# A change to a kernel

A Trainium2 kernel in raw Bass. Each change is traced through the code before it is run; then its result is given, and at the end why.

## The inputs

From the reference program:

~~~python
D_MODEL = 1024
BATCH = 1
SEQ = 1024
DEPTH = 2
DEC_BATCH = 8
DEC_SEQ = 16
PAST_LEN = 512
CHUNK = 64
Q_BLOCK = 128
N_A_LAYERS = DEPTH // 2
N_B_LAYERS = DEPTH - N_A_LAYERS
GLA_HEADS = 4
GLA_DK = D_MODEL // 2
GLA_DV = D_MODEL
GLA_DKH = GLA_DK // GLA_HEADS
GLA_DVH = GLA_DV // GLA_HEADS
GATE_RANK = 16
GATE_TAU = 16.0
A_IN = 2 * GLA_DK + 2 * GLA_DV + GATE_RANK
DIFF_HEADS = 8
DIFF_HD = D_MODEL // (2 * DIFF_HEADS)
DIFF_QK = DIFF_HEADS * 2 * DIFF_HD
DIFF_V = DIFF_HEADS * 2 * DIFF_HD
ROPE_DIMS = DIFF_HD // 4
ROPE_THETA = 500000.0
D_FF = 4 * D_MODEL
DEEPNORM_ALPHA = (2 * DEPTH) ** 0.25
DEEPNORM_BETA = (8 * DEPTH) ** -0.25
LN_EPS = 1e-5
RMS_EPS = 1e-5
kernel_name = 'yoco_gla_diffattn_stream_step'
_drawn_inputs = setup_inputs
def setup_inputs(seed: int = 0) -> dict:
    key = jax.random.key(seed)
    ks = jax.random.split(key, 19)
    def nrm(k, shape, scale):
        return jax.random.normal(k, shape, jnp.float32) * scale
    return {
        'x_prompt': nrm(ks[0], (BATCH, SEQ, D_MODEL), 1.0),
        'x_sample': nrm(ks[1], (DEC_BATCH, DEC_SEQ, D_MODEL), 1.0),
        'state_gla': nrm(ks[2], (N_A_LAYERS, DEC_BATCH, GLA_HEADS, GLA_DKH, GLA_DVH), 0.5),
        'cache_k': nrm(ks[3], (DEC_BATCH, PAST_LEN, DIFF_HEADS, 2, DIFF_HD), 1.0),
        'cache_v': nrm(ks[4], (DEC_BATCH, PAST_LEN, DIFF_HEADS, 2 * DIFF_HD), 1.0),
        'w_in_a': nrm(ks[5], (N_A_LAYERS, D_MODEL, A_IN), D_MODEL ** -0.5),
        'w_gate_up_a': nrm(ks[6], (N_A_LAYERS, GATE_RANK, GLA_DK), GATE_RANK ** -0.5),
        'b_gate_a': nrm(ks[7], (N_A_LAYERS, GLA_DK), 0.1),
        'g_norm_a': 1.0 + nrm(ks[8], (N_A_LAYERS, GLA_DVH), 0.01),
        'w_o_a': nrm(ks[9], (N_A_LAYERS, GLA_DV, D_MODEL), GLA_DV ** -0.5 * DEEPNORM_BETA),
        'w_kv': nrm(ks[10], (D_MODEL, DIFF_QK + DIFF_V), D_MODEL ** -0.5),
        'w_q_b': nrm(ks[11], (N_B_LAYERS, D_MODEL, DIFF_QK), D_MODEL ** -0.5),
        'lam_b': nrm(ks[12], (N_B_LAYERS, 4, DIFF_HD), 0.1),
        'g_norm_b': 1.0 + nrm(ks[13], (N_B_LAYERS, 2 * DIFF_HD), 0.01),
        'w_o_b': nrm(ks[14], (N_B_LAYERS, DIFF_V, D_MODEL), DIFF_V ** -0.5 * DEEPNORM_BETA),
        'w_up': nrm(ks[15], (DEPTH, D_MODEL, D_FF), D_MODEL ** -0.5),
        'w_down': nrm(ks[16], (DEPTH, D_FF, D_MODEL), D_FF ** -0.5 * DEEPNORM_BETA),
        'ln_g': 1.0 + nrm(ks[17], (DEPTH, 2, D_MODEL), 0.01),
        'ln_b': nrm(ks[18], (DEPTH, 2, D_MODEL), 0.01),
    }
def setup_inputs(seed=0):
    import zlib
    import numpy as np
    out = dict(_drawn_inputs(seed))
    spreads = {}
    factors = {'g_norm_a': 8.0, 'g_norm_b': 64.0, 'ln_g': 2.794, 'ln_b': 4.163}
    for name, (base, spread) in spreads.items():
        noise = np.random.default_rng([zlib.crc32(name.encode()), seed]).standard_normal(out[name].shape)
        drawn = base * np.exp(spread * noise) if base else spread * noise
        out[name] = __import__('jax').numpy.asarray(drawn.astype(out[name].dtype))
    for name, factor in factors.items():
        out[name] = (out[name] * factor).astype(out[name].dtype)
    return out
~~~

## The kernel

This version passes the check below. Parts that the changes do not touch are left out, as marked.

~~~python
from contextlib import ExitStack
import numpy as np
import concourse.bass as bass
from concourse import mybir
F32 = mybir.dt.float32
F32R = mybir.dt.float32r
ALU = mybir.AluOpType
ACT = mybir.ActivationFunctionType
AX = mybir.AxisListType
P = 128
D = 1024
KT = D // P
TILES = 9
PT = TILES - 1
TOK = TILES * P
GROUP = 3
NG = TILES // GROUP
# ... lines 18 to 20 left out
H_B, HD, VD = 8, 64, 128
STREAMS, SEQ_S = 8, 16
PAST = 512
FF = 4 * D
FC = 512
NFC = FF // FC
ROT = HD // 4 // 2
ALPHA = float(4 ** 0.25)
LAMBDA_INIT = 0.8 - 0.6 * float(np.exp(-0.3))
EPS = 1e-5
PASSES = ((0, 0), (0, 1), (1, 0))
# ... lines 32 to 67 left out
def encoder_step(nc, x_prompt, x_sample, state_gla, cache_k, cache_v, w_in, w_gate, b_gate, g_norm_a,
# ... lines 69 to 74 left out
    O_W = base
    O_RAW = O_W + 4 * 2 * 1024 * 4
    O_XT = O_RAW + 4 * 1024 * 4
    O_Q = O_XT + 2 * KT * TOK * 4
    O_V = O_Q + TILES * D * 4
    O_TMP = O_V + TILES * D * 4
    O_C = O_TMP + 11264
    wsplit = at("wsplit", O_W, [P, 4, 2, 1024], F32R)
# ... lines 83 to 88 left out
    X = at("x_res", O_Q, [P, TILES, D])
# ... lines 90 to 92 left out
    hT = at("hT", O_V, [P, 2, 4, TOK], F32R)
# ... lines 94 to 104 left out
    lng = at("lng", O_TMP, [P, 2, D])
# ... lines 106 to 118 left out
    gnb = at("gnb", O_TMP + 8192, [P, VD])
    lamt = at("lamt", O_TMP + 8704, [P, 4, HD])
# ... lines 121 to 127 left out
    kqS = at("kqS", O_RAW + 8192, [P, 2, D])
# ... lines 129 to 156 left out
    ms = stats[:, 112:120].rearrange("p (a b) -> p a b", a=4)
# ... lines 158 to 175 left out
    q_scr = nc.dram_tensor("q_scr", (TILES, P, D), F32, kind="Internal").ap()
    o_scr = nc.dram_tensor("o_scr", (TILES, P, D), F32, kind="Internal").ap()
    kv_dst = [[k_prompt[0].rearrange("(t p) h c d -> t p (h c d)", p=P)[t] for t in range(PT)]
# ... lines 179 to 185 left out
    ps = ctx.enter_context(nc.psum_tensor("ps", [P, 8, 512], F32))
# ... lines 187 to 195 left out
    lo_done = sem("lo_done")
    w_used = sem("w_used")
    t_full = sem("t_full")
    t_hi = sem("t_hi")
    t_free = sem("t_free")
    g_full = sem("g_full")
    g_free = sem("g_free")
# ... lines 203 to 247 left out
    lng_in = sem("lng_in")
# ... lines 249 to 251 left out
    ln_norm = sem("ln_norm")
    ln_gain = sem("ln_gain")
# ... lines 254 to 278 left out
    lam_in = sem("lam_in")
# ... lines 280 to 282 left out
    gnb_in = sem("gnb_in")
    o_out0 = sem("o_out0")
    o_out1 = sem("o_out1")
    S_in = sem("S_in")
# ... lines 287 to 313 left out
    up_done = sem("up_done")
# ... lines 315 to 321 left out
    TU_LOG = TU_Q + 8 * NG
    TU_O1 = TU_LOG + H_A * NG
# ... lines 324 to 327 left out
    TU_L[1] = TU_UP[0] + NFC * 4 * NG
# ... lines 329 to 333 left out
    GU_O = GU_R + 2 * TILES
    GU_MLP = [GU_O + 2 * TILES, 0]
    GU_KVQ = GU_MLP[0] + NFC * 2 * TILES
    GU_O2 = GU_KVQ + 6 * TILES
    GU_MLP[1] = GU_O2 + 2 * TILES
    G_QK, G_V, G_R, G_O = 0, 8, 16, 24
    G_MLP = [32, 0]
    G_KVQ = G_MLP[0] + 8 * NFC
    G_O2 = G_KVQ + 24
    G_MLP[1] = G_O2 + 8
    G_TOTAL = G_MLP[1] + 8 * NFC
# ... lines 345 to 347 left out
            return [(i % 2, range(i + 1), 6 * h + i // 2)]
        return [(0, range(4), 6 * h + i - 2), (1, range(4, i + 1), 6 * h + i - 2)]
    STEPS = H_B * PT
# ... lines 351 to 362 stand in the diff
        used = [0]
        def count():
            used[0] += 1
            return (w_used, used[0])
        def of_product(use):
            free.extend([count(), count(), count(), (g_full, use + TILES)])
        for use in (GU_V, GU_R, GU_O):
            of_product(use)
            of_product(use + TILES)
        for lay in range(2):
            first = {e[2]: e[0] + 1 for e in after_norm(lay) if e[1] == "up" and e[3] == NG - 1}
            for c in range(NFC):
# ... lines 375 to 386 stand in the diff
    def _(sp):
        def load(g, src, n):
            if g >= 4:
                sp.wait_ge(lo_done, g - 3)
            sp.dma_start(raw[:, g % 4, :].rearrange("p (k n) -> p k n", n=n),
                         src.rearrange("(k p) n -> p k n", p=P)).then_inc(raw_in[g % 4], 16)
        def load_p(g, w, u):
            for j in range(4):
                load(g + j, w[j * 256:(j + 1) * 256, u * 512:(u + 1) * 512], 512)
# ... lines 396 to 406 left out
        sp.dma_start(gna_g[:], g_norm_a[0:1, :].broadcast_to([P, DV])).then_inc(gna_in, 16)
# ... lines 408 to 410 left out
        sp.wait_ge(t_free, TU_Q)
        sp.dma_start(wgu[:], w_gate[0]).then_inc(wgu_in, 16)
        for u in range(2):
            load_p(G_V + 4 * u, w_in[0, :, 1024:2048], u)
# ... lines 415 to 424 left out
        sp.wait_ge(g_full, GU_O)
# ... lines 426 to 441 left out
        sp.wait_ge(g_free, GU_O)
        def norm_params(n):
            if n:
                sp.wait_ge(ln_done, TILES * n)
            for i, w in enumerate((ln_g, ln_b)):
                sp.dma_start(lng[:, i, :], w[n // 2, n % 2:n % 2 + 1, :].broadcast_to([P, D])).then_inc(lng_in, 16)
        def mlp_loads(lay, c):
# ... lines 449 to 453 left out
            for q in range(4):
                nh, kp = q // 2, q % 2
                load_at(g + 4 + q, q, row[kp * 256:(kp + 1) * 256, nh * 512:(nh + 1) * 512], 512)
        def load_at(g, slot, src, n):
            sp.wait_ge(lo_done, g - 3)
            sp.dma_start(raw[:, slot, :].rearrange("p (k n) -> p k n", n=n),
                         src.rearrange("(k p) n -> p k n", p=P)).then_inc(raw_in[slot], 16)
        sp.wait_ge(Ss_done, 2 * STREAMS)
        for t in range(TILES):
            sp.dma_start(X[:, t, :], x_scr[t]).then_inc(x_res_in, 16)
        sp.wait_ge(gated, TILES)
        norm_params(0)
        load_p(G_O + 4, w_o_a[0], 1)
        mlp_loads(0, 0)
        norm_params(1)
        for c in range(1, NFC):
            mlp_loads(0, c)
        def pair_in(i):
            h, mat, part = i // 4, i % 4 // 2, i % 2
            src = k_prompt[0].rearrange("(t p) h c d -> p t h c d", p=P)[:, :, h] if mat == 0 else \
                q_scr[0:PT].rearrange("t p (h c d) -> p t h c d", h=H_B, c=2)[:, :, h]
            if i >= 2:
                sp.wait_ge(p_full, 2 * i - 2)
            for dup in range(2):
                for t in range(4):
                    sp.dma_start(kqd[:, i % 2, t, :, dup, :], src[:, 4 * part + t]).then_inc(h_kq[i % 2], 16)
        n = 0
        for u in range(6):
            w, col = (w_kv, u * 512) if u < 4 else (w_q[0], (u - 4) * 512)
            load_p(G_KVQ + 4 * u, w[:, col:col + 512], 0)
            if u:
                for t in range(TILES):
                    sp.wait_ge(kv_done, n + 1)
# ... lines 487 to 507 stand in the diff
            sp.dma_start(vhead[:, h % 3], v_prompt[0].rearrange("(t p) h v -> p t h v", p=P)[:, :, h]).then_inc(h_v[h % 3], 16)
        def out_o(s):
            sp.wait_ge(ob_done, s + 1)
            h, i = s // PT, s % PT
            sp.dma_start(o_scr[i, :, h * P:(h + 1) * P], osb[:, s % 2, :]).then_inc(o_out[s % 2], 16)
# ... lines 513 to 524 stand in the diff
            sp.dma_start(Kc[:, b % 2], cache_k[b].rearrange("(t p) h c d -> p t (h c d)", p=P)).then_inc(kc_in[b % 2], 16)
        def cached_values_in(b):
            if b >= 2:
                sp.wait_ge(s2_pv, 2 * (b - 1))
            sp.dma_start(Vc[:, b % 2], cache_v[b].rearrange("(t p) h v -> p t (h v)", p=P)).then_inc(vc_in[b % 2], 16)
        for s in range(STEPS):
            if s % 2 == 0 and 7 + s // 2 < 4 * H_B:
# ... lines 532 to 537 stand in the diff
                keys_in(0)
            out_o(s)
        sp.wait_ge(o_full, STEPS)
        keys_in(1)
        sp.dma_start(vS[:], kv_dst[1][PT]).then_inc(vS_in, 16)
# ... lines 543 to 566 left out
        load_p(G_O2 + 4, w_o_b[0], 1)
        sp.wait_ge(t_free, TU_O2 + 2 * TILES)
# ... lines 569 to 571 left out
        for c in range(1, NFC):
            mlp_loads(1, c)
        for t in range(TILES):
            sp.wait_ge(ln_done, 3 * TILES + t + 1)
            sp.dma_start(y_dst[t], X[:, t, :]).then_inc(y_out, 16)
        sp.wait_ge(y_out, 16 * TILES)
    @block.gpsimd
    def _(pool):
        def split_lo(g):
            pool.wait_ge(hi_done, g + 1)
            nc.gpsimd.tensor_tensor(wsplit[:, g % 4, 1, :], raw[:, g % 4, :],
                                    wsplit[:, g % 4, 0, :].bitcast(F32), ALU.subtract).then_inc(lo_done, 1)
        def power(p):
            pool.wait_ge(o_ms, p + 1)
            nc.gpsimd.tensor_tensor(rs4[:, p % 4, :], ms[:, p % 4, :], cst[:, C_NH:C_NH + 2],
                                    ALU.pow).then_inc(o_rs, 1)
        pool.wait_ge(c_in, 16)
        for g in range(4):
            split_lo(g)
        pool.wait_ge(gl_hi, 1)
        nc.gpsimd.tensor_tensor(wgls[:, 1], wglr[:], wgls[:, 0].bitcast(F32), ALU.subtract).then_inc(gl_lo, 1)
        for g in range(4, G_O + 4):
# ... lines 594 to 632 stand in the diff
            ins = fn(*a)
            if done is None:
                pp[0] += 1
                ins.then_inc(att_small, 1)
                pool.wait_ge(att_small, pp[0])
            else:
                ins.then_inc(done, 1)
        tt, ts = nc.gpsimd.tensor_tensor, nc.gpsimd.tensor_scalar
        def balance(s):
# ... lines 642 to 644 left out
            small(tt, gf[:, r:r + 1], ls[:, r, 0:1], rl[:, r, 1:2], ALU.mult)
            small(tt, gf[:, r:r + 1], gf[:, r:r + 1], nlam, ALU.mult, done=g_done)
            small(tt, rq[:, r:r + 1], ls[:, r, 0:1], ls[:, r, 0:1], ALU.mult)
            small(ts, rq[:, r:r + 1], rq[:, r:r + 1], EPS, None, ALU.mult)
        def factor(s):
# ... lines 650 to 652 left out
            small(tt, of[:, r:r + 1], oms[:, r:r + 1], cst[:, C_NH:C_NH + 1], ALU.pow, done=f_done)
        pool.wait_ge(nl_done, 1)
        for s in range(STEPS + 2):
            if s < STEPS:
# ... lines 657 to 662 stand in the diff
        pool.wait_ge(S_z, 1)
        pool.wait_ge(ps_z, 1)
        pool.wait_ge(S_cp, 4)
        def queries(b):
            if b >= 2:
                pool.wait_ge(s2_full, 2 * (b - 1))
            for c in range(2):
                for hh in range(4):
                    col = 32 * hh + 16 * c
                    nc.gpsimd.tensor_copy(Qbd[c * HD:(c + 1) * HD, b % 2, hh::4, col:col + 16],
                                          QTs[c * HD:(c + 1) * HD, hh::4, b * 16:b * 16 + 16]).then_inc(S_qb, 1)
                pool.wait_ge(S_qb, 8 * b + 4 * (c + 1))
        def coefficient(w):
# ... lines 676 to 679 left out
            small(tt, coef[:, r:r + 1], coef[:, r:r + 1], sgl, ALU.mult, done=s2_co)
# ... lines 681 to 684 left out
        def sample_rstd(w):
            pool.wait_ge(s2_sq, w + 1)
            small(ts, ssS[:, w:w + 1], ssS[:, w:w + 1], EPS, None, ALU.add)
            small(tt, rsS[:, w:w + 1], ssS[:, w:w + 1], cst[:, C_NH:C_NH + 1], ALU.pow, done=s2_rs)
# ... lines 689 to 705 left out
    def _(act):
        def split_hi(g):
            act.wait_ge(raw_in[g % 4], 16 * (g // 4 + 1))
            if g >= 4:
                act.wait_ge(*QUARTER_FREE[g - 4])
            nc.scalar.activation(wsplit[:, g % 4, 0, :], raw[:, g % 4, :], ACT.Copy).then_inc(hi_done, 1)
# ... lines 712 to 748 left out
        for u in range(2):
            for grp in range(NG):
                for t in range(GROUP):
                    use = GU_R + n
                    act.wait_ge(g_full, use + 1)
# ... lines 754 to 785 left out
        act.wait_ge(qk_done, 3 * H_A * NG)
        act.wait_ge(g_full, GU_O)
# ... lines 788 to 813 left out
                                     ACT.Square, accum_out=ss[:, p % 4, k:k + 1]).then_inc(o_sq, 1)
        act.wait_ge(Ss_done, 2 * STREAMS)
        act.wait_ge(st_out, 16 * (1 + STREAMS))
# ... lines 817 to 828 stand in the diff
            act.wait_ge(up_sq, 96 * lay + k + 1)
            nc.scalar.activation(hT[:, 0, m, ng * GW:(ng + 1) * GW], hsq[:, k % 2, :], ACT.Copy).then_inc(up_h, 1)
        def residual_norm(lay, g):
            n = 2 * lay
            norm(n, 0)
# ... lines 834 to 842 stand in the diff
                        norm(n, 2)
                else:
                    hidden(lay, k, p, q)
                    k += 1
                    if q == NG - 1:
                        split_hi(G_MLP[lay] + 4 + p)
        def mlp(lay):
            g = G_MLP[lay]
            for c in range(NFC):
                if c:
                    for m in range(4):
                        for ng in range(NG):
                            k = 12 * c + 3 * m + ng
                            hidden(lay, k, m, ng)
                        split_hi(g + 8 * c + 4 + m)
# ... lines 858 to 879 stand in the diff
        def prepare(i):
            h, j = i // 8, i % 8
            act.wait_ge(p_full, i + 1)
# ... lines 883 to 888 left out
        def exponentials(s, c):
# ... lines 890 to 895 left out
            nc.scalar.activation(PR[:, s % 4, c, 0:w], ps[:, 2 * c:2 * c + 2, :].rearrange("p a n -> p (a n)")[:, 0:w],
                                 ACT.Exp, bias=nmx[:, s % 2, c:c + 1], scale=HD ** -0.5,
# ... lines 898 to 908 left out
        def out_square(s):
# ... lines 910 to 914 left out
            nc.scalar.activation(osq[:], ps[:, 7, 0:P], ACT.Square, scale=VD ** -0.5,
# ... lines 916 to 921 left out
        for s in range(-1, STEPS + 2):
# ... lines 923 to 926 left out
            if 0 <= s - 1 < STEPS:
                weights_out(s - 1)
            if s + 1 < STEPS:
# ... lines 930 to 935 stand in the diff
                act.wait_ge(ps_z, 1)
            else:
                act.wait_ge(s2_at, w - 1)
# ... lines 939 to 941 left out
            nc.scalar.activation(PS[:, w % 2, 0:512], ps[:, w % 2, :], ACT.Exp, bias=nmx[:, w % 2, 0:1],
                                 scale=HD ** -0.5, accum_out=ls[:, w % 2, 0:1]).then_inc(s2_ex, 1)
            nc.scalar.activation(PS[:, w % 2, 512 + 16 * b:528 + 16 * b], ps[:, 2, 0:16], ACT.Exp,
                                 bias=nmx[:, w % 2, 0:1], scale=HD ** -0.5,
# ... lines 946 to 952 left out
        def sample_square(w):
# ... lines 954 to 959 left out
            nc.scalar.activation(sqS[:], oW[:, w, :], ACT.Square, scale=VD ** -0.5,
# ... lines 961 to 982 left out
            for half in range(2):
                transposed_hi(TU_O2 + 2 * t + half, XTR[0], t, half)
        for j in range(4):
# ... lines 986 to 993 stand in the diff
        def t_bank(u):
            if u >= 2:
                pe.wait_ge(t_free, u - 1)
            return 6 + u % 2
        def transposes(u, src, t, half):
            b = t_bank(u)
            for k in range(4):
                last = nc.tensor.transpose(ps[:, b, k * P:(k + 1) * P],
                                           src[:, t, (4 * half + k) * P:(4 * half + k + 1) * P], ident)
            last.then_inc(t_full, 1)
        def quarter_cols(g, u, xt, ng, M=P, w=None):
            b = t_bank(u)
            for k in range(KT):
                for i, (a, c) in enumerate(PASSES):
                    st = wsplit[:, g % 4, a, k * P:(k + 1) * P] if w is None else w[:, a, k, :]
                    last = nc.tensor.matmul(ps[0:M, b, 0:GW], st, xt[:, c, k, ng * GW:(ng + 1) * GW],
                                            start=(k == 0 and i == 0), stop=(k == KT - 1 and i == 2))
            last.then_inc(t_full, 1)
        def product(g, use, xt, before=None):
            for grp in range(NG):
                for j in range(4):
                    if before:
                        before(4 * grp + j)
                    pe.wait_ge(lo_done, g + j + 1)
                    for t in range(GROUP):
                        u = use + grp * GROUP + t
                        if j == 0 and u >= 6:
                            pe.wait_ge(g_free, u - 5)
                        tok = (grp * GROUP + t) * P
# ... lines 1023 to 1028 left out
                        if j == 3:
                            last.then_inc(g_full, 1)
                    if grp == NG - 1 and j < 3:
                        last.then_inc(w_used, 1)
# ... lines 1033 to 1037 left out
        pe.wait_ge(t_free, TU_GL)
        pe.wait_ge(gl_lo, 1)
        for ng in range(NG):
            quarter_cols(0, TU_GL + ng, XTR[0], ng, M=16, w=wgls)
        for m in range(8):
            pe.wait_ge(lo_done, m + 1)
            for ng in range(NG):
                quarter_cols(m, TU_Q + 3 * m + ng, XTR[0], ng)
        def logits(v_step):
            def f(step):
# ... lines 1048 to 1050 left out
                h, ng = LOG_AT[step]
# ... lines 1052 to 1062 left out
        pe.wait_ge(g_free, GU_O)
        pe.wait_ge(t_free, TU_O1)
        pe.wait_ge(qk_done, 3 * H_A * NG)
# ... lines 1066 to 1105 left out
        tok = slice(PT * P, TOK)
# ... lines 1107 to 1139 left out
                    last = nc.tensor.matmul(ps[:, i % 4, k * DV:(k + 1) * DV], ktb[:, b, h * P:(h + 1) * P],
                                            vO[:, PT, h * DV:(h + 1) * DV], start=True, stop=True)
                last.then_inc(peS_kv, 1)
        for t in range(TILES):
# ... lines 1144 to 1173 stand in the diff
            quarter_cols(m, u, xt, ng)
        def product_norm(lay, g, use, xt_in, xt_out):
            seq = after_norm(lay)
            def first_group(step):
                if 8 <= step < 11:
                    for u, _, t, half in seq[2 * (step - 8):2 * (step - 8) + 2]:
                        if half == 0:
                            pe.wait_ge(ln_done, 2 * lay * TILES + t + 1)
                        transposes(u, X, t, half)
            product(g, use, xt_in)
            product(g + 4, use + TILES, xt_in, before=first_group)
            k = 0
            for u, kind, p, q in seq[2 * GROUP:]:
                if kind == "tr":
                    if q == 0:
# ... lines 1189 to 1196 stand in the diff
            for c in range(NFC):
                if c:
                    for m in range(4):
# ... lines 1200 to 1206 stand in the diff
        def next_group(step):
            if step % 4 == 0:
                grp = step // 4
                for t in range(grp * GROUP, (grp + 1) * GROUP):
                    pe.wait_ge(ln_done, TILES + t + 1)
                    for half in range(2):
                        transposes(TU_L[1] + 2 * t + half, X, t, half)
                pe.wait_ge(t_free, TU_L[1] + 2 * GROUP * (grp + 1))
        for u in range(6):
            product(G_KVQ + 4 * u, GU_KVQ + TILES * u, XTR[3], before=next_group if u == 0 else None)
        pe.wait_ge(g_free, GU_O2)
        pe.wait_ge(t_free, TU_O2)
# ... lines 1219 to 1279 left out
        pe.wait_ge(S_in, 32)
# ... lines 1281 to 1364 left out
        pe.wait_ge(t_free, TU_O2 + 2 * TILES)
# ... lines 1366 to 1368 left out
    def _(dve):
        def transposed_lo(u, xt, t, half, n_hi):
            dve.wait_ge(t_hi, n_hi)
            dst = slice(t * P, (t + 1) * P)
            nc.vector.tensor_tensor(xt[:, 1, 4 * half:4 * half + 4, dst],
                                    ps[:, 6 + u % 2, :].rearrange("p (k n) -> p k n", n=P),
                                    xt[:, 0, 4 * half:4 * half + 4, dst].bitcast(F32),
                                    ALU.subtract).then_inc(t_free, 1)
# ... lines 1377 to 1381 left out
        for ng in range(NG):
            u = TU_GL + ng
            dve.wait_ge(t_full, u + 1)
            if ng == 0:
                dve.wait_ge(t_free, TU_GL)
            nc.vector.tensor_copy(glT[ng], ps[0:16, 6 + u % 2, 0:GW]).then_inc(t_free, 1)
        for m in range(8):
            for ng in range(NG):
# ... lines 1390 to 1392 left out
                if m < 4:
                    nc.vector.tensor_scalar(dst, ps[:, 6 + u % 2, 0:GW], float(DK) ** -0.5, None,
                                            ALU.mult).then_inc(t_free, 1)
                else:
                    nc.vector.tensor_copy(dst, ps[:, 6 + u % 2, 0:GW]).then_inc(t_free, 1)
        chain = 0
        for step in range(24):
            if step in LOG_AT:
                h, ng = LOG_AT[step]
# ... lines 1402 to 1412 left out
                dve.sem_inc(t_free, 1)
# ... lines 1414 to 1429 left out
                nc.vector.tensor_tensor(q, q, geb[:], ALU.mult).then_inc(qk_done, 1)
                nc.vector.tensor_tensor(k, k, genb[:], ALU.mult).then_inc(qk_done, 1)
                if ng < 2:
                    nc.vector.tensor_copy(elast[:, h, 6 * ng:6 * ng + 6], geb[:, CH - 1::CH]).then_inc(qk_done, 1)
# ... lines 1434 to 1436 left out
            if step % 4 == 3:
                for t in range(GROUP):
                    use = GU_V + (step // 4) * GROUP + t
                    dve.wait_ge(g_full, use + 1)
                    if step == 11 or step == 23:
                        dve.wait_ge(t_full, 0 + TU_LOG + min(H_A * NG, 12))  if 0 else None
                    tile = use % TILES
                    nc.vector.tensor_copy(vO[:, tile, (use // TILES) * 512:(use // TILES + 1) * 512],
                                          ps[:, use % 6, :]).then_inc(g_free, 1)
# ... lines 1446 to 1449 left out
        for n in range(2 * TILES):
# ... lines 1451 to 1458 left out
            nc.vector.tensor_tensor(sio[:, n % 2, :], ps[:, use % 6, :], sie[:, n % 2, :],
                                    ALU.mult).then_inc(ro_done, 1)
            dve.wait_ge(ro_done, n + 1)
            dve.sem_inc(g_free, 1)
        def mask(s):
# ... lines 1464 to 1466 left out
            nc.vector.tensor_tensor(attm[:, s % 2, :], ps[:, 1, 0:P], cst[:, C_MP:C_MP + P],
                                    ALU.mult).then_inc(at_m, 1)
        def update(s):
            t, h = s // H_A, s % H_A
            dve.wait_ge(pe_kv, 2 * s + 1)
            if t:
                dve.wait_ge(pe_o, s - 3)
                nc.vector.scalar_tensor_tensor(S[:, 1, h, :], S[:, 0, h, :], elast[:, h, 2 * t:2 * t + 1],
                                               ps[:, 2, 0:DV], ALU.mult, ALU.add).then_inc(s_upd, 1)
# ... lines 1476 to 1481 left out
            nc.vector.scalar_tensor_tensor(S[:, 0, h, :], S[:, 1, h, :], elast[:, h, 2 * t + 1:2 * t + 2],
                                           ps[:, 3, 0:DV], ALU.mult, ALU.add).then_inc(s_upd, 1)
# ... lines 1484 to 1501 left out
        dve.wait_ge(qk_done, 3 * H_A * NG)
        dve.wait_ge(g_full, GU_O)
        dve.wait_ge(gna_in, 16)
        for h in range(H_A):
            nc.vector.tensor_tensor(ktS[:, h, :].rearrange("p (b s) -> p b s", b=STREAMS),
                                    qkT[:, 1, h, PT * P:TOK].rearrange("p (b s) -> p b s", b=STREAMS),
                                    elast[:, h, 16:24].unsqueeze(2).broadcast_to([P, STREAMS, SEQ_S]),
                                    ALU.mult).then_inc(ktS_done, 1)
# ... lines 1510 to 1523 left out
        nc.vector.tensor_tensor(attS[:], ps[:, 1, :].rearrange("p (h n) -> p h n", h=H_A),
                                cst[:, C_MS:C_MS + P].unsqueeze(1).broadcast_to([P, H_A, P]),
                                ALU.mult).then_inc(attS_done, 1)
# ... lines 1527 to 1541 left out
        def gate(t):
# ... lines 1543 to 1545 left out
            nc.vector.tensor_tensor(vO[:, t, :], vO[:, t, :], rin[:, t % 2, :], ALU.mult).then_inc(gated, 1)
# ... lines 1547 to 1557 left out
        def residual(u, t, nh, scale):
            dve.wait_ge(g_full, u + 1)
            x = X[:, t, nh * 512:(nh + 1) * 512]
            if scale is None:
                nc.vector.tensor_tensor(x, x, ps[:, u % 6, :], ALU.add).then_inc(g_free, 1)
            else:
                nc.vector.scalar_tensor_tensor(x, x, scale, ps[:, u % 6, :], ALU.mult, ALU.add).then_inc(g_free, 1)
        def norm(n, grp, use_end):
            tiles = range(grp * GROUP, (grp + 1) * GROUP)
            dve.wait_ge(g_free, use_end)
            for t in tiles:
                i = n * TILES + t
                for k in range(2):
                    nc.vector.bn_stats(bst[:, i % 3, 6 * k:6 * k + 6], X[:, t, k * 512:(k + 1) * 512]).then_inc(ln_st, 1)
                dve.wait_ge(ln_st, 3 * i + 2)
                nc.vector.bn_aggr(mv[:, i % 3, :], bst[:, i % 3, :]).then_inc(ln_st, 1)
                dve.wait_ge(ln_st, 3 * i + 3)
                nc.vector.tensor_scalar(mv[:, i % 3, 1:2], mv[:, i % 3, 1:2], EPS, None, ALU.add).then_inc(ln_var, 1)
            for t in tiles:
                i = n * TILES + t
                dve.wait_ge(ln_rstd, i + 1)
                nc.vector.scalar_tensor_tensor(nmr[:, i % 3:i % 3 + 1], mv[:, i % 3, 0:1], -1.0,
                                               rstd[:, i % 3:i % 3 + 1], ALU.mult, ALU.mult).then_inc(ln_nmr, 1)
            for t in tiles:
                i = n * TILES + t
                dve.wait_ge(ln_gain, i + 1)
                nc.vector.tensor_tensor(X[:, t, :], X[:, t, :], lng[:, 1, :], ALU.add).then_inc(ln_done, 1)
        def hidden(lay, k, u, m, ng):
            if k >= 2:
                dve.wait_ge(up_done, 96 * lay + k - 1)
# ... lines 1588 to 1590 left out
            dve.sem_inc(t_free, 1)
        def hidden_lo(lay, k, m, ng):
            dve.wait_ge(up_h, 96 * lay + k + 1)
            dst = slice(ng * GW, (ng + 1) * GW)
            nc.vector.tensor_tensor(hT[:, 1, m, dst], hsq[:, k % 2, :], hT[:, 0, m, dst].bitcast(F32),
                                    ALU.subtract).then_inc(up_done, 1)
        def product_norm(lay, use, xt):
# ... lines 1598 to 1606 left out
            seq = after_norm(lay)
            for u, _, t, half in seq[:2 * GROUP]:
                lo_of(u, xt, t, half)
            norm(n, 1, use + 2 * GROUP)
            for t in range(2 * GROUP, TILES):
                residual(use + t, t, 1, ALPHA)
            k, last = 0, None
            for u, kind, p, q in seq[2 * GROUP:]:
                if kind == "tr":
# ... lines 1616 to 1619 left out
                    if (p, q) == (2 * GROUP - 1, 1):
                        norm(n, 2, use + TILES)
                else:
                    hidden(lay, k, u, p, q)
# ... lines 1624 to 1628 left out
        def mlp(lay):
            n = 2 * lay + 1
            for c in range(NFC):
                if c:
                    for m in range(4):
                        for ng in range(NG):
                            k = 12 * c + 3 * m + ng
                            hidden(lay, k, TU_UP[lay] + k, m, ng)
# ... lines 1637 to 1653 stand in the diff
                    lo_of(TU_L[1] + 2 * t + half, XTR[3], t, half)
        nr = [0]
        for u in range(6):
            for t in range(TILES):
                n = u * TILES + t
                use = GU_KVQ + n
                dve.wait_ge(g_full, use + 1)
                if n >= 6:
                    dve.wait_ge(kv_out[n % 6], 16 * (n // 6))
                if u in (2, 3):
                    nc.vector.tensor_copy(kvs[:, n % 6, :], ps[:, use % 6, :]).then_inc(kv_done, 1)
                    dve.wait_ge(kv_done, n + 1)
                    dve.sem_inc(g_free, 1)
                    continue
                nc.vector.tensor_copy(kvs[:, n % 6, :], ps[:, use % 6, :]).then_inc(g_free, 1)
                dve.wait_ge(g_free, use + 1)
                v = kvs[:, n % 6, :].rearrange("p (g d) -> p g d", d=HD)
                x1, x2 = v[:, :, 0:ROT], v[:, :, ROT:2 * ROT]
                cos = cst[:, C_COS + t * ROT:C_COS + (t + 1) * ROT].unsqueeze(1).broadcast_to([P, 8, ROT])
                sin = cst[:, C_SIN + t * ROT:C_SIN + (t + 1) * ROT].unsqueeze(1).broadcast_to([P, 8, ROT])
                r = [rtmp[:, n % 2, i] for i in range(4)]
                for i, (x, tab) in enumerate(((x1, cos), (x2, sin), (x2, cos), (x1, sin))):
                    nc.vector.tensor_tensor(r[i], x, tab, ALU.mult).then_inc(rope, 1)
# ... lines 1677 to 1683 left out
        dve.wait_ge(lam_in, 16)
        dve.wait_ge(gnb_in, 16)
        for i in range(2):
            nc.vector.tensor_tensor(lamp[:, i, :], lamt[:, 2 * i, :], lamt[:, 2 * i + 1, :], ALU.mult).then_inc(chain_v, 1)
        dve.wait_ge(chain_v, 2)
        for i in range(2):
            nc.vector.reduce_sum(lam2[:, i:i + 1], lamp[:, i, :], AX.X).then_inc(lam_p, 1)
        nc.vector.tensor_scalar(gnb[:], gnb[:], 1.0 - LAMBDA_INIT, None, ALU.mult).then_inc(chain_v, 1)
# ... lines 1692 to 1696 left out
        nc.vector.scalar_tensor_tensor(sgl, cst[:, C_SG + 1:C_SG + 2], nlam, cst[:, C_SG:C_SG + 1],
                                       ALU.mult, ALU.add).then_inc(nl_done, 1)
        def prepare(i):
# ... lines 1700 to 1706 left out
            else:
                q = QS[HD:P, h % 2, c, cols]
                nc.vector.tensor_tensor(q, ps[HD:P, p_bank(i), :], q.bitcast(F32), ALU.subtract).then_inc(p_free, 1)
        def maxima(s, c):
# ... lines 1711 to 1714 left out
            nc.vector.reduce_max(mx[:, s % 2, c:c + 1], ps[:, 2 * c:2 * c + 2, :].rearrange("p a n -> p (a n)")[:, 0:w],
                                 AX.X).then_inc(mx_done, 1)
            dve.wait_ge(mx_done, 2 * s + c + 1)
            nc.vector.tensor_scalar(nmx[:, s % 2, c:c + 1], mx[:, s % 2, c:c + 1], -float(HD) ** -0.5, None,
                                    ALU.mult).then_inc(nmx_done, 1)
        def combine(s):
# ... lines 1721 to 1723 left out
            nc.vector.scalar_tensor_tensor(PR[:, s % 4, 0, 0:w], PR[:, s % 4, 1, 0:w], gf[:, s % 4:s % 4 + 1],
                                           PR[:, s % 4, 0, 0:w], ALU.mult, ALU.add).then_inc(cb_done, 1)
# ... lines 1726 to 1734 left out
        def out_norm(s):
# ... lines 1736 to 1739 left out
            nc.vector.scalar_tensor_tensor(osb[:, s % 2, :], oraw[:, s % 2, :], of[:, s % 4:s % 4 + 1], gnb[:],
                                           ALU.mult, ALU.mult).then_inc(ob_done, 1)
# ... lines 1742 to 1769 left out
        def maxima2(w):
            dve.wait_ge(s2_full, w + 1)
            nc.vector.reduce_max(mx[:, w % 2, 0:1], ps[:, w % 2, :], AX.X).then_inc(chain_v, 1)
            nc.vector.reduce_max(mx[:, w % 2, 1:2], ps[:, 2, 0:16], AX.X).then_inc(chain_v, 1)
# ... lines 1774 to 1776 left out
            nc.vector.tensor_scalar(nmx[:, w % 2, 0:1], mx[:, w % 2, 0:1], -float(HD) ** -0.5, None,
                                    ALU.mult).then_inc(s2_mx, 1)
        def combination(w):
# ... lines 1780 to 1782 left out
            nc.vector.tensor_scalar(CM[:, w % 2, :], cst[:, C_SEL:C_SEL + P], coef[:, w % 2:w % 2 + 1], None,
                                    ALU.mult).then_inc(s2_cm, 1)
# ... lines 1785 to 1790 left out
        def sample_norm(w):
            dve.wait_ge(s2_rs, w + 1)
            nc.vector.scalar_tensor_tensor(oW[:, w, :], oW[:, w, :], rsS[:, w:w + 1], gnb[:],
                                           ALU.mult, ALU.mult).then_inc(s2_fin, 1)
# ... lines 1795 to 1812 left out
        for w in range(2 * STREAMS - 3, 2 * STREAMS):
            sample_norm(w)
        for t in range(TILES):
            for half in range(2):
# ... lines 1817 to 1824 stand in the diff
_OUTS = [(1, 1024, 1024), (8, 16, 1024), (1, 1, 4, 128, 256), (1, 1024, 8, 2, 64), (1, 1024, 8, 128),
         (1, 8, 4, 128, 256), (8, 16, 8, 2, 64), (8, 16, 8, 128)]
def kernel(**inputs):
# ... lines 1828 to 1836 left out
    for i, shape in enumerate(_OUTS):
# ... lines 1838 to 1841 left out
~~~

## The check

Each version is built for the chip and then run in the instruction-level simulator with its race detector on. The run must end, and the outputs must be finite and agree with the reference within bounds. A version can fail by a data race, a semaphore race, a deadlock, NaN or inf, wrong values, a read of memory that it has not written, or a refusal by the build. The simulator fills memory that was never written with NaN and refuses most reads of bytes that still belong to an earlier tile.

## Change 1, to the kernel above

~~~diff
--- before.py
+++ after.py
@@ -351,12 +351,11 @@
     def p_bank(i):
         return 4 + i % 4 if i < 8 else 4
     def after_norm(lay):
-        seq = [("tr", t, half) for t in range(GROUP) for half in range(2)]
-        seq += [("up", 0, 0), ("up", 1, 0)]
-        seq += [("tr", t, half) for t in range(GROUP, 2 * GROUP) for half in range(2)]
-        seq += [("up", 0, 1), ("up", 1, 1)]
-        seq += [("tr", t, half) for t in range(2 * GROUP, TILES) for half in range(2)]
-        seq += [("up", 0, 2), ("up", 1, 2)] + [("up", m, n) for m in (2, 3) for n in range(NG)]
+        def tr(grp):
+            return [("tr", t, half) for t in range(grp * GROUP, (grp + 1) * GROUP) for half in range(2)]
+        def up(ng, *ms):
+            return [("up", m, ng) for m in ms]
+        seq = (tr(0) + up(0, 0, 1, 2) + tr(1) + up(0, 3) + up(1, 0, 1, 2) + tr(2) + up(1, 3) + up(2, 0, 1, 2, 3))
         return [(TU_L[2 * lay] + i, *e) for i, e in enumerate(seq)]
     def quarter_use():
         free = [(t_full, TU_Q + 3 * m + 3) for m in range(8)]
@@ -375,12 +374,16 @@
                 for m in range(4):
                     free.append((t_full, first[m] if c == 0 else TU_UP[lay] + 12 * c + 3 * m + NG))
                 for nh in range(2):
-                    free.extend([count(), (g_full, GU_MLP[lay] + (2 * c + nh + 1) * TILES)])
+                    done = TILES * (nh + 1) if c < NFC - 1 else 5 * GROUP + GROUP * nh
+                    free.extend([count(), (g_full, GU_MLP[lay] + 2 * TILES * c + done)])
             if lay == 0:
                 for u in range(8):
                     of_product(GU_KVQ + TILES * u)
         return free
     QUARTER_FREE = quarter_use()
+    FIRST_UP = [e[2:] for e in after_norm(0) if e[1] == "up"]
+    DOWN_ORDER = [[(nh, grp) for nh in range(2) for grp in range(NG)],
+                  [(nh, grp) for grp in range(NG) for nh in range(2)]]
     LOG_AT = {2 * i: (i // NG, i % NG) for i in range(H_A * NG)}
     block = ctx.enter_context(nc.Block())
     @block.sync
@@ -487,21 +490,20 @@
                     sp.dma_start(kv_dst[(u - 1) // 2][t][:, (u - 1) % 2 * 512:(u - 1) % 2 * 512 + 512],
                                  kvs[:, n % 6, :]).then_inc(kv_out[n % 6], 16)
                     n += 1
+        load_p(G_O2, w_o_b[0], 0)
         sp.wait_ge(ln_done, 2 * TILES)
         for i in range(6):
             sp.wait_ge(kv_out[i], 16 * 2 * TILES // 6)
         pair_in(0)
         pair_in(1)
+        sp.dma_start(lamt[:], lam[0:1].broadcast_to([P, 4, HD])).then_inc(lam_in, 16)
+        sp.dma_start(gnb[:], g_norm_b[0:1, :].broadcast_to([P, VD])).then_inc(gnb_in, 16)
         for t in range(TILES):
             sp.wait_ge(kv_done, n + 1)
             sp.dma_start(kv_dst[2][t][:, 512:1024], kvs[:, n % 6, :]).then_inc(kv_out[n % 6], 16)
             n += 1
-        load_p(G_O2, w_o_b[0], 0)
-        sp.dma_start(lamt[:], lam[0:1].broadcast_to([P, 4, HD])).then_inc(lam_in, 16)
-        sp.dma_start(gnb[:], g_norm_b[0:1, :].broadcast_to([P, VD])).then_inc(gnb_in, 16)
         for i in range(6):
             sp.wait_ge(kv_out[i], 16 * TILES)
-        sp.wait_ge(lo_done, G_O2 + 4)
         def values_in(h):
             if h >= 3:
                 sp.wait_ge(o_full, PT * (h - 2))
@@ -513,12 +515,12 @@
         pair_in(2)
         pair_in(3)
         sp.wait_ge(g_full, GU_O2)
-        for h in range(3):
-            values_in(h)
-        for i in range(4, 7):
-            pair_in(i)
-        for i, src in enumerate((kv_dst[0][PT], q_scr[PT])):
-            sp.dma_start(kqS[:, i, :], src).then_inc(S_in, 16)
+        values_in(0)
+        pair_in(4)
+        values_in(1)
+        pair_in(5)
+        pair_in(6)
+        values_in(2)
         def keys_in(b):
             if b >= 2:
                 sp.wait_ge(k_tr, 8 * (b - 1))
@@ -532,6 +534,10 @@
                 pair_in(7 + s // 2)
             if s % PT == PT - 1 and s // PT + 3 < H_B:
                 values_in(s // PT + 3)
+            if s == PT:
+                sp.wait_ge(lo_done, G_O2 + 4)
+                for i, src in enumerate((kv_dst[0][PT], q_scr[PT])):
+                    sp.dma_start(kqS[:, i, :], src).then_inc(S_in, 16)
             if s == STEPS - PT:
                 sp.wait_ge(p_full, 8 * H_B)
                 sp.wait_ge(s_full, 2 * (STEPS - PT))
@@ -594,39 +600,45 @@
             split_lo(g)
         for p in range(2 * PT + 2):
             power(p)
-        def norm(n, grp):
-            for t in range(grp * GROUP, (grp + 1) * GROUP):
-                i = n * TILES + t
+        def rstds(n, grp):
+            for i in range(n * TILES + grp * GROUP, n * TILES + (grp + 1) * GROUP):
                 pool.wait_ge(ln_var, i + 1)
                 nc.gpsimd.tensor_tensor(rstd[:, i % 3:i % 3 + 1], mv[:, i % 3, 1:2], cst[:, C_NH:C_NH + 1],
                                         ALU.pow).then_inc(ln_rstd, 1)
+        def gain(n, t):
+            pool.wait_ge(ln_norm, n * TILES + t + 1)
+            if t == 0:
+                pool.wait_ge(lng_in, 32 * (n + 1))
+            nc.gpsimd.tensor_tensor(X[:, t, :], X[:, t, :], lng[:, 0, :], ALU.mult).then_inc(ln_gain, 1)
+        def norm(n, grp):
+            rstds(n, grp)
             for t in range(grp * GROUP, (grp + 1) * GROUP):
-                i = n * TILES + t
-                pool.wait_ge(ln_norm, i + 1)
-                if t == 0:
-                    pool.wait_ge(lng_in, 32 * (n + 1))
-                nc.gpsimd.tensor_tensor(X[:, t, :], X[:, t, :], lng[:, 0, :], ALU.mult).then_inc(ln_gain, 1)
+                gain(n, t)
         def product_norm(n, g):
             norm(n, 0)
-            norm(n, 1)
+            rstds(n, 1)
             for j in range(4):
                 split_lo(g + 4 + j)
+                if j < GROUP:
+                    gain(n, GROUP + j)
             norm(n, 2)
         def mlp(lay):
             g = G_MLP[lay]
             for j in range(8 * NFC - 4):
                 split_lo(g + 4 + j)
             norm(2 * lay + 1, 0)
+            rstds(2 * lay + 1, 1)
             for j in range(4):
-                if g + 8 * NFC + j < G_TOTAL:
+                if j < GROUP:
+                    gain(2 * lay + 1, GROUP + j)
+                if lay == 0:
                     split_lo(g + 8 * NFC + j)
-            norm(2 * lay + 1, 1)
             norm(2 * lay + 1, 2)
         for j in range(4):
             split_lo(G_O + 4 + j)
         product_norm(0, G_O + 4)
         mlp(0)
-        for g in range(G_KVQ + 4, G_O2 + 4):
+        for g in range(G_KVQ + 4, G_O2):
             split_lo(g)
         pp = [0]
         def small(fn, *a, done=None):
@@ -657,6 +669,8 @@
                 balance(s)
             if s >= 2:
                 factor(s - 2)
+            if 2 <= s < 6:
+                split_lo(G_O2 + s - 2)
         pool.wait_ge(att_done, 1)
         nc.gpsimd.memset(Qbd[:], 0.0).then_inc(S_z, 1)
         nc.gpsimd.memset(PS[:, :, 512:640], 0.0).then_inc(ps_z, 1)
@@ -817,12 +831,16 @@
         for t in range(TILES):
             for half in range(2):
                 transposed_hi(TU_O1 + 2 * t + half, XTR[1], t, half)
-        def norm(n, grp):
+        def norm(n, grp, between=None, after=None):
             for t in range(grp * GROUP, (grp + 1) * GROUP):
                 i = n * TILES + t
+                if between:
+                    between(t - grp * GROUP)
                 act.wait_ge(ln_nmr, i + 1)
                 nc.scalar.activation(X[:, t, :], X[:, t, :], ACT.Identity, bias=nmr[:, i % 3:i % 3 + 1],
                                      scale=rstd[:, i % 3:i % 3 + 1]).then_inc(ln_norm, 1)
+                if after:
+                    after(t - grp * GROUP)
         def hidden(lay, k, m, ng):
             act.wait_ge(up_r, 96 * lay + k + 1)
             nc.scalar.activation(hsq[:, k % 2, :], hsq[:, k % 2, :], ACT.Square).then_inc(up_sq, 1)
@@ -834,9 +852,8 @@
             k = 0
             for i, (u, kind, p, q) in enumerate(after_norm(lay)):
                 if i == 2 * GROUP:
-                    norm(n, 1)
-                    for j in range(4):
-                        split_hi(g + 4 + j)
+                    norm(n, 1, between=lambda j: split_hi(g + 4 + j))
+                    split_hi(g + 4 + GROUP)
                 if kind == "tr":
                     transposed_hi(u, XTR[2 if lay == 0 else 4], p, q)
                     if (p, q) == (2 * GROUP - 1, 1):
@@ -858,22 +875,24 @@
                 if c < NFC - 1:
                     for j in range(4):
                         split_hi(g + 8 * c + 8 + j)
-            for j in range(4):
-                if j == 2:
-                    norm(2 * lay + 1, 0)
-                if g + 8 * NFC + j < G_TOTAL:
-                    split_hi(g + 8 * NFC + j)
+            norm(2 * lay + 1, 0)
+            if lay == 0:
+                norm(1, 1, after=lambda j: split_hi(g + 8 * NFC + j))
+                split_hi(g + 8 * NFC + GROUP)
+            else:
+                norm(3, 1)
+                norm(3, 2)
         for j in range(4):
             split_hi(G_O + 4 + j)
         residual_norm(0, G_O + 4)
         mlp(0)
         for grp in range(NG):
-            if grp:
+            if grp == 2:
                 norm(1, grp)
             for t in range(grp * GROUP, (grp + 1) * GROUP):
                 for half in range(2):
                     transposed_hi(TU_L[1] + 2 * t + half, XTR[3], t, half)
-        for g in range(G_KVQ + 4, G_O2 + 4):
+        for g in range(G_KVQ + 4, G_O2):
             split_hi(g)
         act.wait_ge(lam_p, 2)
         nc.scalar.activation(lam2, lam2, ACT.Exp).then_inc(lam_e, 1)
@@ -930,6 +949,8 @@
                 exponentials(s + 1, 1)
             if 0 <= s - 2:
                 out_square(s - 2)
+            if 0 <= s < 4:
+                split_hi(G_O2 + s)
         def exps2(w):
             act.wait_ge(s2_mx, w + 1)
             if w < 2:
@@ -986,8 +1007,6 @@
             split_hi(G_O2 + 4 + j)
         residual_norm(1, G_O2 + 4)
         mlp(1)
-        for grp in (1, 2):
-            norm(3, grp)
     @block.tensor
     def _(pe):
         tf = [0]
@@ -1144,30 +1163,30 @@
             pe.wait_ge(gated, t + 1)
             for half in range(2):
                 transposes(TU_O1 + 2 * t + half, vO, t, half)
-        def down(g, use, hidden):
-            for nh in range(2):
-                for grp in range(NG):
-                    for kp in range(2):
-                        q = 2 * nh + kp
-                        pe.wait_ge(lo_done, g + q + 1)
-                        if nh == 0:
-                            pe.wait_ge(up_done, hidden + (4, 10)[kp] + grp)
-                        for t in range(GROUP):
-                            v = nh * TILES + grp * GROUP + t
-                            if kp == 0:
-                                pe.wait_ge(g_free, use + v - 5)
-                            tok = (grp * GROUP + t) * P
-                            for k in range(2):
-                                for i, (a, b) in enumerate(PASSES):
-                                    last = nc.tensor.matmul(
-                                        ps[:, v % 6, :], hT[:, a, 2 * kp + k, tok:tok + P],
-                                        wsplit[:, q, b, k * 512:(k + 1) * 512],
-                                        start=(kp == 0 and k == 0 and i == 0),
-                                        stop=(kp == 1 and k == 1 and i == 2))
-                            if kp == 1:
-                                last.then_inc(g_full, 1)
-                            elif t == GROUP - 1 and grp == NG - 1:
-                                last.then_inc(w_used, 1)
+        def down(g, use, hidden, order):
+            v = 0
+            for nh, grp in order:
+                for kp in range(2):
+                    q = 2 * nh + kp
+                    pe.wait_ge(lo_done, g + q + 1)
+                    if nh == 0:
+                        pe.wait_ge(up_done, hidden[kp][grp])
+                    for t in range(GROUP):
+                        if kp == 0:
+                            pe.wait_ge(g_free, use + v + t - 5)
+                        tok = (grp * GROUP + t) * P
+                        for k in range(2):
+                            for i, (a, b) in enumerate(PASSES):
+                                last = nc.tensor.matmul(
+                                    ps[:, (v + t) % 6, :], hT[:, a, 2 * kp + k, tok:tok + P],
+                                    wsplit[:, q, b, k * 512:(k + 1) * 512],
+                                    start=(kp == 0 and k == 0 and i == 0),
+                                    stop=(kp == 1 and k == 1 and i == 2))
+                        if kp == 1:
+                            last.then_inc(g_full, 1)
+                        elif t == GROUP - 1 and grp == NG - 1:
+                            last.then_inc(w_used, 1)
+                v += GROUP
         def up(lay, k, u, m, ng, xt, g):
             if ng == 0:
                 pe.wait_ge(lo_done, g + m + 1)
@@ -1189,8 +1208,8 @@
                         pe.wait_ge(ln_done, 2 * lay * TILES + p + 1)
                     transposes(u, X, p, q)
                 else:
-                    if p == 0 and q < NG:
-                        pe.wait_ge(t_free, seq[0][0] + {0: 6, 1: 14, 2: 22}[q])
+                    if p == 0:
+                        pe.wait_ge(t_free, max(e[0] for e in seq if e[1] == "tr" and e[2] // GROUP == q) + 1)
                     up(lay, k, u, p, q, xt_out, G_MLP[lay])
                     k += 1
         def mlp(lay, xt):
@@ -1200,7 +1219,11 @@
                         for ng in range(NG):
                             k = 12 * c + 3 * m + ng
                             up(lay, k, TU_UP[lay] + k, m, ng, xt, G_MLP[lay] + 8 * c)
-                down(G_MLP[lay] + 8 * c + 4, GU_MLP[lay] + 2 * TILES * c, 96 * lay + 12 * c)
+                n = 96 * lay + 12 * c
+                hidden = [[n + 4 + grp for grp in range(NG)], [n + 10 + grp for grp in range(NG)]]
+                if c == 0:
+                    hidden = [[n + FIRST_UP.index((2 * kp + 1, grp)) + 1 for grp in range(NG)] for kp in range(2)]
+                down(G_MLP[lay] + 8 * c + 4, GU_MLP[lay] + 2 * TILES * c, hidden, DOWN_ORDER[c == NFC - 1])
         pe.wait_ge(t_free, TU_O1 + 2 * TILES)
         product_norm(0, G_O, GU_O, XTR[1], XTR[2])
         mlp(0, XTR[2])
@@ -1637,17 +1660,19 @@
                             if k % 12:
                                 hidden_lo(lay, k - 1, *divmod(k % 12 - 1, 3))
                     hidden_lo(lay, 12 * c + 11, 3, 2)
-                for nh in range(2):
-                    for grp in range(NG):
-                        for t in range(grp * GROUP, (grp + 1) * GROUP):
-                            residual(GU_MLP[lay] + 2 * TILES * c + nh * TILES + t, t, nh, None if c else ALPHA)
-                        if c == NFC - 1 and nh == 1 and grp == 0:
-                            norm(n, 0, GU_MLP[lay] + 2 * TILES * c + TILES + GROUP)
+                use = GU_MLP[lay] + 2 * TILES * c
+                for nh, grp in DOWN_ORDER[c == NFC - 1]:
+                    for t in range(grp * GROUP, (grp + 1) * GROUP):
+                        residual(use, t, nh, None if c else ALPHA)
+                        use += 1
+                    if c == NFC - 1 and nh == 1:
+                        if grp < 2 or lay == 1:
+                            norm(n, grp, use)
         dve.wait_ge(x_res_in, 16 * TILES)
         product_norm(0, GU_O, XTR[2])
         mlp(0)
         for grp in range(NG):
-            if grp:
+            if grp == 2:
                 norm(1, grp, GU_KVQ)
             for t in range(grp * GROUP, (grp + 1) * GROUP):
                 for half in range(2):
@@ -1817,8 +1842,6 @@
                 lo_of(TU_O2 + 2 * t + half, XTR[0], t, half)
         product_norm(1, GU_O2, XTR[4])
         mlp(1)
-        for grp in (1, 2):
-            norm(3, grp, GU_MLP[1] + 2 * TILES * NFC)
     ctx.close()
 _INS = ['x_prompt', 'x_sample', 'state_gla', 'cache_k', 'cache_v', 'w_in_a', 'w_gate_up_a', 'b_gate_a',
         'g_norm_a', 'w_o_a', 'w_kv', 'w_q_b', 'lam_b', 'g_norm_b', 'w_o_b', 'w_up', 'w_down', 'ln_g', 'ln_b']
~~~

### Trace

1. Hunks in order.
 - `after_norm`: interleaving of 18 transposes and 12 ups; banks 6 and 7.
 - `QUARTER_FREE`, `FIRST_UP`, `DOWN_ORDER`: g_full and up_done thresholds.
 - SP: `load_p(G_O2)` moves up, `lamt` and `gnb` loads move up, the `lo_done` wait goes, `values_in` and `pair_in` interleave, `kqS` loads at `s == PT`.
 - Pool: `rstds`/`gain` split; `split_lo(G_O2..)` moves into attention.
 - ACT: `norm` hooks; `split_hi(G_O2..)` moves into attention; norms 1 and 3 regroup.
 - PE: `down` takes an order; t_free and up_done waits are computed.
 - DVE: last chunk follows `DOWN_ORDER`; norms move inside `mlp`.

2. Sequence. Indices: tr(0) 0-5, three ups 6-8, tr(1) 9-14, four ups 15-18, tr(2) 19-24, five ups 25-29. The total is 30, as before, so the TU_UP offsets hold. PE's wait for p == 0 becomes base+6, base+15 and base+25, each the last transpose of its group plus one. Does every up have its group? Up (3,0) at index 15 uses group 0, already waited; (3,1) at 25 uses group 1, waited at 16. For each m, ng 0 comes first, so the `lo_done` wait inside `up` still precedes the later groups, and ng 2 comes last, so `first[m]` still frees the quarter. Closed.

3. up_done for chunk 0. `FIRST_UP` is (0,0),(1,0),(2,0),(3,0),(0,1), and so on. Thresholds: kp 0 gives n+2, n+6, n+10; kp 1 gives n+4, n+8, n+12. up_done rises with k in that same order, so n+6 covers (0,1) and (1,1). For later chunks k is 12c+3m+ng, giving n+4+grp and n+10+grp. These agree.

4. Can the new early ups deadlock? PE's up (2,0) at index 8 needs `lo_done` 35, that is `split_lo(34)`. ACT order: split_hi 32, norm tile 3, split_hi 33, norm 4, split_hi 34, norm 5, split_hi 35. Pool: rstds(1), split_lo 32, gain 3, split_lo 33, gain 4, split_lo 34, gain 5, split_lo 35. The orders match. split_hi 32 waits for w_used from product group 2, j 0, whose transposes need only group 0's `ln_done`. ACT has already handled those six transposes. DVE finishes its six lo parts and then runs `norm(n, 1, ...)`, which feeds ln_var and ln_nmr without any up. No cycle.

5. Last `down`. Order (0,0),(1,0),(0,1),(1,1),(0,2),(1,2) takes uses 0-2, 3-5, up to 15-17. q 0 is released by w_used at uses 12-14, q 1 by g_full 15, q 2 by w_used at 15-17, q 3 by g_full 18. `5 * GROUP + GROUP * nh` gives 15 and 18, and the count order is q 0 then q 2. Bank: GU_MLP is a multiple of 6 (36+18), so `(v + t) % 6` agrees with DVE's `u % 6`; `use += 1` walks the same order and `nh` selects the matching half of X.

6. Does DVE's `norm(1, 1)` block PE while ACT waits on PE? Before that norm DVE has given 12 g_free. Use 17 needs base+12, so PE can finish every use. ACT's split_hi of quarters 0 to 3 can therefore pass. Pool does gain 3, split_lo 0, gain 4, and so on, against ACT norm 3, split_hi 0, norm 4. No cycle. Norm(1,2) remains in the later loop on DVE and ACT, while Pool calls it last in `mlp(0)`; PE reaches its `ln_done` only at step 8, after groups 0 and 1 are transposed and multiplied with g_free already available. For layer 1 all three norms are inside `mlp(1)` on the three engines.

7. Are rstd, mv and nmr (slot i % 3) overwritten early? Pool's `rstds(n, 1)` follows ln_var of group 1, which DVE issues after waiting for ln_gain of group 0, and hence after ACT's reads. For group 2 the same wait covers group 1. Closed.

8. Moved O2 split. SP's four loads wait for lo_done up to G_O2, reached once the last KVQ quarters are split; those need product u = 4, whose outputs SP has already sent. Output of u = 5 is still pending, but u = 5 is not needed for that count. ACT splits at s 0-3, Pool at s 2-5. Pool's s needs ACT's s-2, already behind it in the pipeline. SP's `lo_done` wait at s = 8 comes after `out_o(7)`; Pool has no dependence on it.

9. `kqS` at O_RAW+8192 covers raw slots 2 and 3. Does it overwrite unsplit weights? Its DMA now follows `sp.wait_ge(lo_done, G_O2 + 4)`, and each split_lo follows its split_hi, so both readers are finished. Its DRAM sources were covered by the kv_out 16 * TILES waits. wsplit kept these weights through attention in the old code too, since they were split before it. The lower half of raw has no printed attention tenant; left-out declarations could place one there.

10. SP order: `values_in(0)` precedes `pair_in(4)`; `pair_in(6)` waits for p_full 10, which follows values for head 0. Head 2's values are needed only at step 16. All three still follow g_full GU_O2. No stall found.

11. `lamt` and `gnb` occupy O_TMP+8192 to O_TMP+9728. The DMAs now run while rope for u = 5 may still be active on DVE. lng ends at O_TMP+8192, so no overlap there. `hsq` readers finished before `ln_done` 18. The address of `rtmp` is in left-out lines, so no overlap can be claimed. The consumers still wait for lam_in and gnb_in.

12. Forecast: the printed counts agree at every new wait, and the blocking norms leave PE enough free banks. The riskiest new access is the late reading of raw by split_lo during attention, closed against `kqS` by `sp.wait_ge(lo_done, G_O2 + 4)`. The remaining doubt is a race through an unseen alias of raw or of the lamt/gnb bytes. A pass is expected.

Verdict before the run: it passes the check (chance of passing: 73 in 100).

### Result

The version passed the check.

## Why change 1 passed

A near version deadlocked:

~~~text
DeadlockException: Deadlock detected!
simulate(): machine quiescent with 14 timeline(s) still parked — deadlock:
  Core 0: PL waits for ACT, ACT waits for PE, PE waits for SP, SP waits for PL.
  Core 0: PL is stuck at I-1718 (TensorTensor, kernel.py:644): osq_done (Sem204) is 3 and must be >= 4. ACT I-4529 (Activation, kernel.py:933) would add 1, but comes 5 instructions after I-4521, where ACT is stuck; 60 more instructions would add to it.
  Core 0: ACT is stuck at I-4521 (Activation, kernel.py:906): p_full (Sem190) is 14 and must be >= 15. PE I-15684 (Matmult, 
~~~

From that version to this one:

~~~diff
--- before.py
+++ after.py
@@ -522,7 +522,4 @@
         pair_in(6)
         values_in(2)
-        sp.wait_ge(lo_done, G_O2 + 4)
-        for i, src in enumerate((kv_dst[0][PT], q_scr[PT])):
-            sp.dma_start(kqS[:, i, :], src).then_inc(S_in, 16)
         def keys_in(b):
             if b >= 2:
@@ -538,4 +535,8 @@
             if s % PT == PT - 1 and s // PT + 3 < H_B:
                 values_in(s // PT + 3)
+            if s == PT:
+                sp.wait_ge(lo_done, G_O2 + 4)
+                for i, src in enumerate((kv_dst[0][PT], q_scr[PT])):
+                    sp.dma_start(kqS[:, i, :], src).then_inc(S_in, 16)
             if s == STEPS - PT:
                 sp.wait_ge(p_full, 8 * H_B)
~~~

The easiest place to break was SP's `sp.wait_ge(lo_done, G_O2 + 4)`. It must come before the `kqS` loads, which fill bytes 8192 to 16384 of `raw`, slots 2 and 3. The change moves the last `split_lo` into Pool's attention loop, at s = 5 after `factor(3)`.

The near version waited before SP's loop, hence before `pair_in(7)`, which that loop issues at s = 0. Each pair gives two p_full counts (`2 * i - 2`), so pair 7 supplies counts 15 and 16. The message shows the ring: Pool short of osq_done 4, ACT short of p_full 15, PE waiting for SP, SP waiting for Pool. The printed part of the message does not name SP's wait, but the two versions differ only in the place of this lo_done wait and of the `kqS` loads behind it. With Pool stuck before its last split, lo_done stands one short of G_O2 + 4.

The passing version puts the wait under `if s == PT`. By then SP has issued `pair_in(7)` through `pair_in(11)` and run `out_o(7)`, whose `ob_done` 8 needs `factor(7)`. Pool runs that at s = 9, after its last split at s = 5, so the moved wait is already met when SP reaches it. It still keeps `kqS` off unsplit weights, and `pe.wait_ge(S_in, 32)` stands after attention.

The rule comes from the code and the message: a queue must not wait for a later stage before issuing the loads which that stage needs. The kernel before the change could wait early because its splits preceded attention.

On a chip. No chip run of this version is shown, and a pass in the simulator leaves that open.

The trace in hindsight. Step 8 decided it by placing the wait after `out_o(7)`, but it never named `pair_in(7)`, the load that an earlier wait withholds, nor that `out_o(7)` already implies the last split. Its "Pool has no dependence on it" is false: Pool's later steps depend on SP's later pairs through ACT and PE, such as `pair_in(12)` at s = 10; the four splits do not. Step 9's slots 2 and 3 and step 10's p_full 10 recount correctly. Steps 9 and 11 rested on left-out declarations for `raw`'s lower half, `hsq` and `rtmp`; the pass settles, for the simulator, that no race arose there.

To carry over. When work moves into a pipelined loop, check whether any queue waits for it before issuing loads that the loop needs to reach it. Here, count the loads issued before `sp.wait_ge(lo_done, G_O2 + 4)`.
